# A change to a kernel

A Trainium2 kernel in Tile. Each change is traced through the code before it is run; then its result is given, and at the end why.

## The inputs

From the reference program:

~~~python
D_MODEL = 1024
BATCH = 1
SEQ = 256
DEPTH = 1
HEAD_DIM = 64
DA_HEADS = 4
DA_QK = DA_HEADS * 2 * HEAD_DIM
DA_V = DA_HEADS * 2 * HEAD_DIM
NA_HEADS = 8
NA_W = NA_HEADS * HEAD_DIM
GRID_W = 64
NA_ROWS = 8
NA_COLS = 16
Q_BLOCK = 128
D_FF = int(math.ceil(8 * D_MODEL / 3 / 256) * 256)
IN_COLS = 2 * DA_QK + DA_V + 3 * NA_W + 2 * D_MODEL
EPS = 1e-6
NEG = -1e30
MLA_HEADS = 8
MLA_NOPE_DIM = 64
MLA_ROPE_DIM = 32
MLA_QK_DIM = MLA_NOPE_DIM + MLA_ROPE_DIM
MLA_V_DIM = 64
MLA_WIDTH = MLA_HEADS * MLA_V_DIM
MLA_Q_RANK = 384
MLA_KV_RANK = 256
ROPE_THETA = 10000.0
GLA_HEADS = 4
GLA_DV = D_MODEL // 2
GLA_DK = GLA_DV // 2
GLA_HEAD_K = GLA_DK // GLA_HEADS
GLA_HEAD_V = GLA_DV // GLA_HEADS
GLA_GATE_RANK = 16
GLA_GATE_TAU = 16.0
GLA_CHUNK = 64
D_FF_2 = -(-8 * D_MODEL // (3 * 256)) * 256
NORM_EPS = 1e-6
IN_SIZES = (MLA_Q_RANK, MLA_KV_RANK, MLA_ROPE_DIM,
            GLA_DK, GLA_DK, GLA_DV, GLA_GATE_RANK, GLA_DV,
            D_MODEL, D_MODEL)
def setup_inputs(seed=0):
    out = dict(first_inputs(seed))
    for name, value in second_inputs(seed + 1).items():
        if name != "x":
            out[name + "_2"] = value
    return out
def setup_inputs(seed=0):
    import zlib
    import numpy as np
    out = dict(_drawn_inputs(seed))
    spreads = {}
    factors = {'subln_w': 3.056,
     'rpb': 2.714,
     'post_mix_w': 2.982,
     'pre_ffn_w': 3.124,
     'post_ffn_w': 4.538,
     'ln_mix_2': 6.456,
     'mla_norm_cq_2': 8.0,
     'mla_norm_ckv_2': 8.0,
     'gla_b_gate_2': 6.942,
     'gla_norm_2': 8.0,
     'ln_ffn_2': 16.566,
     'final_norm_2': 8.075}
    for name, (base, spread) in spreads.items():
        noise = np.random.default_rng([zlib.crc32(name.encode()), seed]).standard_normal(out[name].shape)
        drawn = base * np.exp(spread * noise) if base else spread * noise
        out[name] = __import__('jax').numpy.asarray(drawn.astype(out[name].dtype))
    for name, factor in factors.items():
        out[name] = (out[name] * factor).astype(out[name].dtype)
    return out
~~~

## The kernel

This version passes the check below. Parts that the changes do not touch are left out, as marked.

~~~python
from contextlib import ExitStack
import numpy as np
import concourse.bass as bass
import concourse.tile as tile
from concourse import mybir
from concourse.masks import make_identity
F32 = mybir.dt.float32
F32R = mybir.dt.float32r
BF16 = mybir.dt.bfloat16
I32 = mybir.dt.int32
U8 = mybir.dt.uint8
AF = mybir.ActivationFunctionType
ALU = mybir.AluOpType
AX = mybir.AxisListType
P = 128
D = 1024
S = 256
KD = D // P
EPS = 1e-6
NEG = -1e30
NFF = 11
P2 = 100
PR = 100
CH = 2048
LEVELS = (32, 16, 8, 4, 2, 1)
INV_FREQ = (
    1.0, 0.5623413324356079, 0.3162277638912201, 0.17782793939113617,
    0.10000000149011612, 0.05623412877321243, 0.03162277862429619, 0.017782794311642647,
    0.009999999776482582, 0.005623413249850273, 0.003162277862429619, 0.0017782794311642647,
    0.0010000000474974513, 0.000562341301701963, 0.0003162277862429619, 0.00017782794020604342,
)
def constants():
    p = np.arange(P)
    s = np.arange(S)
    dist = np.stack([-np.abs(t * P + p[:, None] - s[None, :]) for t in range(2)], axis=1)
# ... lines 36 to 45 left out
    for h in (64,) + LEVELS:
        same = (i // (2 * h)) == (j // (2 * h))
        masks.append(same & ((i // h) % 2 == 1) & ((j // h) % 2 == 0))
    masks.append(i == j)
    levels = np.stack(masks, axis=1).reshape(P, 8 * P)
    return {
# ... lines 52 to 57 left out
def body(tc, I, out, probe=None):
    nc = tc.nc
    V, A, G, T = nc.vector, nc.scalar, nc.gpsimd, nc.tensor
    ctx = ExitStack()
    with ctx:
        cst = ctx.enter_context(tc.tile_pool(name="cst", bufs=1))
        wp = ctx.enter_context(tc.tile_pool(name="wp", bufs=3))
        sb = ctx.enter_context(tc.tile_pool(name="sb", bufs=1))
        sm = ctx.enter_context(tc.tile_pool(name="sm", bufs=4))
        pp = ctx.enter_context(tc.tile_pool(name="pp", bufs=8, space=bass.MemoryType.PSUM))
        ctx.enter_context(tc.manual_schedule(engines={mybir.EngineType.PE}))
        uid = [0]
        def nm(s):
            uid[0] += 1
            return f"{s}_{uid[0]}"
        def bank():
            return pp.tile([P, 512], F32, tag="ps", name=nm("ps"))
        def acc():
            return bank(), bank()
        def small(shape, dt=F32):
            return sm.tile(list(shape), dt, tag=f"s{shape[-1]}_{len(shape)}", name=nm("s"), bufs=12 if shape[-1] == 1 else 6)
        def const(name, shape, dt=F32, bcast=False):
            t = cst.tile(list(shape), dt, tag=name, name=name)
            G.dma_start(out=t, in_=I[name].to_broadcast(list(shape)) if bcast else I[name])
            return t
        norm_w = {}
        def load_norm(name, src, eng=G):
            w = sb.tile([P, D], F32, tag="normw", name=nm("normw"), bufs=2)
            eng.dma_start(out=w, in_=src.to_broadcast([P, D]))
            norm_w[name] = w
        x = []
        for t in range(2):
            x.append(sb.tile([P, D], F32, tag="x", name=nm("x"), bufs=2))
        def load_x(t):
            for c in range(0, D, 512):
                nc.sync.dma_start(out=x[t][:, c:c + 512], in_=I["x"][0, t * P:(t + 1) * P, c:c + 512])
        load_x(0)
        load_norm("pre_mix", I["pre_mix_w"], nc.sync)
        one = cst.tile([P, 1], F32, tag="one", name="one")
        G.memset(one, 1.0)
        eps = cst.tile([P, 1], F32, tag="eps", name="eps")
        G.memset(eps, EPS)
        ident = cst.tile([P, P], F32, tag="ident", name="ident")
        make_identity(nc, ident)
        rows = cst.tile([32, P], F32, tag="rows", name="rows")
        G.memset(rows, 0.0)
# ... lines 104 to 107 left out
        col_of = {}
        for name, r0, n in layout:
            G.dma_start(out=rows[r0:r0 + n, :], in_=I[name].rearrange("o (r p) -> (o r) p", p=P))
            col_of[name] = r0
        cols = cst.tile([P, 32], F32, tag="cols", name="cols")
        halfcols = cst.tile([P, 32], F32, tag="halfcols", name="halfcols")
        subln = cst.tile([P, 1], F32, tag="subln", name="subln")
        def col(name, k=0):
            c = col_of[name] + k
            return cols[:, c:c + 1]
        def make_cols():
            cp = bank()
            T.transpose(cp[:, :32], rows, ident[:32, :32])
            V.tensor_copy(cols, cp[:, :32])
            V.tensor_scalar(out=halfcols, in0=cols, scalar1=0.5, scalar2=None, op0=ALU.mult)
            V.tensor_scalar(out=subln, in0=col("subln_w"), scalar1=1.0 - (0.8 - 0.6), scalar2=None, op0=ALU.mult)
        dist = const("c_dist", [P, 2, S])
        colmask = const("c_colmask", [P, 64])
        lv = sb.tile([P, 4, 64], F32, tag="ropet", name="lv")
        for i, name in enumerate(("lambda_q1", "lambda_k1", "lambda_q2", "lambda_k2")):
            G.dma_start(out=lv[:, i, :], in_=I[name].to_broadcast([P, 64]))
        neglam = cst.tile([P, 1], F32, tag="neglam", name="neglam")
        def make_lambda():
            lprod = cst.tile([P, 2, 64], F32, tag="lprod", name="lprod")
            lsum = cst.tile([P, 2], F32, tag="lsum", name="lsum")
            lexp = cst.tile([P, 2], F32, tag="lexp", name="lexp")
            for i in range(2):
                tc.keep_in_program_order(
                    V.tensor_tensor(lprod[:, i, :], lv[:, 2 * i, :], lv[:, 2 * i + 1, :], op=ALU.mult))
            V.tensor_reduce(out=lsum, in_=lprod, op=ALU.add, axis=AX.X)
            tc.keep_in_program_order(A.activation(out=lexp, in_=lsum, func=AF.Exp))
            V.tensor_tensor(neglam, lexp[:, 1:2], lexp[:, 0:1], op=ALU.subtract)
            V.tensor_scalar(out=neglam, in0=neglam, scalar1=0.8 - 0.6, scalar2=None, op0=ALU.subtract)
        rpb = I["rpb_r"]
        na_bias = []
        for hd, (tag, bufs) in enumerate([("at", 3)] * 3 + [("sog", 2)] * 2 + [("gq", 1), ("gk", 1), ("bc", 1)]):
            bias = sb.tile([P, 6, 64], F32, tag=tag, name=nm("nab"), bufs=bufs)
            for s in range(2):
                src = bass.AP(tensor=rpb.tensor, offset=hd * 465 + (5 - s) * 31 + 15 - 63, ap=[[1, 64], [31, 6], [1, 64]])
                G.dma_start(out=bias[s * 64:(s + 1) * 64], in_=src)
            na_bias.append(bias)
        for bias in na_bias:
            G.tensor_tensor(out=bias, in0=bias, in1=colmask.unsqueeze(1).to_broadcast([P, 6, 64]), op=ALU.add)
        load_norm("post_mix", I["post_mix_w"])
        rope_c = cst.tile([P, 2, 32], F32, tag="rope_c", name="rope_c")
        rope_s = cst.tile([P, 2, 32], F32, tag="rope_s", name="rope_s")
        levels = cst.tile([P, 8, P], U8, tag="levels", name="levels")
        late = {}
        def load_second():
            late["causal"] = const("c_causal", [P, S])
            late["inv"] = const("c_inv", [P, 16], bcast=True)
            late["pos"] = cst.tile([P, 2], I32, tag="pos", name="pos")
            G.dma_start(out=late["pos"], in_=I["positions_2"].rearrange("o (t p) -> p (o t)", p=P))
            late["w2"] = cst.tile([16, S], F32, tag="w2", name="w2")
            G.dma_start(out=late["w2"], in_=I["gla_w_gate2_2"][0])
            late["levels"] = sb.tile([P, 8 * P], F32, tag="xn", name="levels_f", bufs=2)
            G.dma_start(out=late["levels"], in_=I["c_levels"])
        def make_second():
            tc.keep_in_program_order(V.tensor_copy(levels.rearrange("p l i -> p (l i)"), late["levels"]))
            posf = cst.tile([P, 2], F32, tag="posf", name="posf")
            tc.keep_in_program_order(V.tensor_copy(posf, late["pos"]))
            halfpi = cst.tile([P, 1], F32, tag="halfpi", name="halfpi")
            G.memset(halfpi, float(np.pi / 2))
            ang = cst.tile([P, 2, 16], F32, tag="ang", name="ang")
            turns = cst.tile([P, 2, 16], F32, tag="turns", name="turns")
            step = cst.tile([P, 2, 16], F32, tag="step", name="step")
# ... lines 174 to 176 left out
            V.tensor_scalar(out=turns, in0=turns, scalar1=12582912.0, scalar2=None, op0=ALU.add)
            V.tensor_scalar(out=turns, in0=turns, scalar1=12582912.0, scalar2=None, op0=ALU.subtract)
            rest = 2 * np.pi
            for i in range(4):
                if i < 3:
                    e = np.floor(np.log2(rest)) - 7
                    part = float(np.floor(rest / 2.0 ** e) * 2.0 ** e)
                else:
                    part = float(np.float32(rest))
                rest -= part
                V.tensor_scalar(out=step, in0=turns, scalar1=part, scalar2=None, op0=ALU.mult)
                V.tensor_tensor(ang, ang, step, op=ALU.subtract)
            pi32 = float(np.nextafter(np.float32(np.pi), np.float32(0)))
            V.tensor_scalar(out=ang, in0=ang, scalar1=pi32, scalar2=-pi32, op0=ALU.min, op1=ALU.max)
            A.activation(out=rope_s[:, :, 16:32], in_=ang, func=AF.Sin)
            V.tensor_scalar(out=rope_s[:, :, 0:16], in0=rope_s[:, :, 16:32], scalar1=-1.0, scalar2=None, op0=ALU.mult)
            A.activation(out=step, in_=ang, func=AF.Abs)
            A.activation(out=rope_c[:, :, 0:16], in_=step, func=AF.Sin, scale=-1.0, bias=halfpi)
            V.tensor_copy(rope_c[:, :, 16:32], rope_c[:, :, 0:16])
        def weights(w, r0, nk, c0, n, cut, slots=None, by=None, pin=False, apart=False):
            hi_op, lo_eng = by or (A.copy, V)
            kept = tc.keep_in_program_order if pin else lambda i: i
            raw = wp.tile([P, CH], F32, tag="raw", name=nm("raw"), bufs=3)
            rv = raw[:, :nk * n].rearrange("p (k c) -> p k c", k=nk)
            ld = nk // 2 if apart else nk
            for k in range(0, nk, ld):
                nc.sync.dma_start(out=rv[:, k:k + ld, :], in_=w[0, r0 + k * P:r0 + (k + ld) * P, c0:c0 + n].rearrange(
                    "(k p) c -> p k c", p=P))
            if slots == "misc":
                tags = (("at", 3),) * 3 + (("sog", 2),) * 2 + (("gq", 1), ("gk", 1), ("bc", 1))
                rooms = [sb.tile([P, 512], F32R, tag=tag, name=nm("wm"), bufs=bufs) for tag, bufs in tags]
                for j in range(4):
                    rp = raw[:, j * 512:(j + 1) * 512]
                    kept(hi_op(rooms[j], rp))
                    kept(lo_eng.tensor_tensor(out=rooms[4 + j], in0=rp, in1=rooms[j].bitcast(F32), op=ALU.subtract))
                return lambda e, i, c, width: rooms[4 * e + 2 * i + c // 512]
            parts = []
            step = (nk + 1) // 2 if cut == "k" else n // 2 if cut == "c" else nk
            for o in range(0, n if cut == "c" else nk, step):
                if cut == "c":
                    rp = rv[:, :, o:o + step]
                else:
                    rp = rv[:, o:min(o + step, nk), :]
                kp, np_ = rp.shape[1], rp.shape[2]
                slot = slots[len(parts)] if slots else "w"
                if slot == "w":
                    pr = [wp.tile([P, CH // 2], F32R, tag=f"w{e}", name=nm(f"w{e}"), bufs=4) for e in "hl"]
                elif slot == "qk":
                    pr = [sb.tile([P, CH // 2], F32R, tag="qk", name=nm(f"w{e}"), bufs=4) for e in "hl"]
                else:
                    both = sb.tile([P, 2, CH // 2], F32R, tag=slot, name=nm("wb"), bufs=2 if slot == "soft" else 1)
                    pr = [both[:, 0], both[:, 1]]
                pr = [q[:, :kp * np_].rearrange("p (k c) -> p k c", k=kp) for q in pr]
                kept(hi_op(pr[0], rp))
                kept(lo_eng.tensor_tensor(out=pr[1], in0=rp, in1=pr[0].bitcast(F32), op=ALU.subtract))
                parts.append(pr)
            def get(e, i, c, width):
                if cut == "c":
                    return parts[c // step][e][:, i, c % step:c % step + width]
                return parts[i // step][e][:, i % step, c:c + width]
            return get
        def split(dst, src, sl, scale=None):
            hi, lo = dst
            if scale is None:
                A.copy(sl(hi), src)
                V.tensor_tensor(sl(lo), src, sl(hi).bitcast(F32), op=ALU.subtract)
            else:
                A.activation(out=sl(hi), in_=src, func=AF.Copy, scale=scale)
                V.scalar_tensor_tensor(out=sl(lo), in0=src, scalar=scale, in1=sl(hi).bitcast(F32),
                                       op0=ALU.mult, op1=ALU.subtract)
        def pair(k, tag, bufs=1, both=False):
            if both:
                t = sb.tile([P, 2, k, S], F32R, tag=tag, name=nm(tag), bufs=bufs)
                return t[:, 0], t[:, 1]
            one_tag = bufs > 2
            return tuple(sb.tile([P, k, S], F32R, tag=tag if one_tag else tag + e, name=nm(tag), bufs=bufs) for e in "hl")
        def passes(ks):
            return [(i, k, 0, b) for i, k in ks for b in range(2)] + [(i, k, 1, 0) for i, k in ks]
        def feat(o, w, c, x, ks, first=True, last=True):
            n = 0
            for i, k, a, b in passes(ks):
                T.matmul(o, w(a, i, c, P), x[b][:, k, :],
                         start=first and n == 0, stop=last and n == 3 * len(ks) - 1)
                n += 1
        def tok(o, x, t, w, c, n, ks, first=True, last=True):
            m = 0
            for i, k, a, b in passes(ks):
                T.matmul(o, x[a][:, k, t * P:(t + 1) * P], w(b, i, c, n),
                             start=first and m == 0, stop=last and m == 3 * len(ks) - 1)
                m += 1
        kk = [(k, k) for k in range(KD)]
        def newton(sd, vm):
            r0, q, r = small([P, 1]), small([P, 1]), small([P, 1])
            V.reciprocal(r0, sd)
            V.scalar_tensor_tensor(out=q, in0=r0, scalar=r0, in1=vm, op0=ALU.mult, op1=ALU.mult)
            V.scalar_tensor_tensor(out=r, in0=q, scalar=1.5, in1=r0, op0=ALU.add, op1=ALU.mult)
            return r
        def rstd_row(src, n):
            ss, sd, vm = small([P, 1]), small([P, 1]), small([P, 1])
            scr = sb.tile([P, 512], BF16, tag="scr", name=nm("scr"), bufs=1)
            A.activation(out=scr[:, :n], in_=src, func=AF.Square, accum_out=ss)
            A.activation(out=sd, in_=ss, func=AF.Sqrt, scale=1.0 / n, bias=eps)
            V.tensor_scalar(out=vm, in0=ss, scalar1=-0.5 / n, scalar2=-0.5 * EPS, op0=ALU.mult, op1=ALU.add)
            return newton(sd, vm)
        def square_sums(ss, src, width, n):
            scr = sb.tile([P, width, n], F32, tag="scr", name=nm("scr"), bufs=1)
            A.activation(out=scr.rearrange("p h e -> p (h e)"), in_=src, func=AF.Square)
            V.tensor_reduce(out=ss, in_=scr, op=ALU.add, axis=AX.X)
        def rsqrt(ss, width, n):
# ... lines 286 to 299 left out
            return y
        def transposed(srcs, t, dst, k0, scale=None, part=P, cuts=False):
            step = 2 if cuts else len(srcs)
            for o in range(0, len(srcs), step):
                b = bank()
                n = min(step, len(srcs) - o)
                for j in range(n):
                    T.transpose(b[:part, j * P:(j + 1) * P], srcs[o + j], ident)
                split(dst, b[:part, :n * P].rearrange("p (j q) -> p j q", j=n),
                      lambda d: d[:part, k0 + o:k0 + o + n, t * P:(t + 1) * P], scale)
        def scaled_rstd(dst, src, w, n):
            sa, sc = small([P, 1]), small([P, 1])
            b0, bm, vm = small([P, 1]), small([P, 1]), small([P, 1])
            sd = small([P, 1])
            for a, acc_ in zip(src, (sa, sc)):
                scr = sb.tile([P, 512], BF16, tag="scr", name=nm("scr"), bufs=1)
                A.activation(out=scr, in_=a, func=AF.Square, accum_out=acc_)
            V.tensor_tensor(dst[0], src[0], w[0], op=ALU.mult)
            V.tensor_scalar(out=b0, in0=sa, scalar1=1.0 / n, scalar2=EPS, op0=ALU.mult, op1=ALU.add)
            V.tensor_scalar(out=bm, in0=sa, scalar1=-0.5 / n, scalar2=-0.5 * EPS, op0=ALU.mult, op1=ALU.add)
            V.tensor_tensor(dst[1], src[1], w[1], op=ALU.mult)
            A.activation(out=sd, in_=sc, func=AF.Sqrt, scale=1.0 / n, bias=b0)
            V.scalar_tensor_tensor(out=vm, in0=sc, scalar=-0.5 / n, in1=bm, op0=ALU.mult, op1=ALU.add)
            return newton(sd, vm)
        def halves(a):
            return [a[:, 0:512], a[:, 512:1024]]
        def norm_to(xt, w, t, dst):
            xn = sb.tile([P, D], F32, tag="xn", name=nm("xn"), bufs=2)
            r = scaled_rstd(halves(xn), halves(xt), halves(w), D)
            for g, a in enumerate(halves(xn)):
                V.tensor_scalar(out=a, in0=a, scalar1=r, scalar2=None, op0=ALU.mult)
                transposed([a[:, j * P:(j + 1) * P] for j in range(4)], t, dst, 4 * g, cuts=g == 0)
        def first_norm(xt, w, t, dst):
            sa, sc, b0, sd, ss, vm = (small([P, 1]) for _ in range(6))
            for a, acc_ in zip(halves(xt), (sa, sc)):
                scr = sb.tile([P, 512], BF16, tag="scr", name=nm("scr"), bufs=1)
                A.activation(out=scr, in_=a, func=AF.Square, accum_out=acc_)
            V.tensor_scalar(out=b0, in0=sa, scalar1=1.0 / D, scalar2=EPS, op0=ALU.mult, op1=ALU.add)
            A.activation(out=sd, in_=sc, func=AF.Sqrt, scale=1.0 / D, bias=b0)
            V.tensor_scalar(out=vm, in0=sc, scalar1=1.0 / D, scalar2=b0, op0=ALU.mult, op1=ALU.add)
            V.tensor_scalar(out=vm, in0=vm, scalar1=-0.5, scalar2=None, op0=ALU.mult)
            r = newton(sd, vm)
            xn = sb.tile([P, D], F32, tag="xn", name=nm("xn"), bufs=2)
            for g, (a, b, c) in enumerate(zip(halves(xn), halves(xt), halves(w))):
                V.scalar_tensor_tensor(out=a, in0=b, scalar=r, in1=c, op0=ALU.mult, op1=ALU.mult)
                transposed([a[:, j * P:(j + 1) * P] for j in range(4)], t, dst, 4 * g, cuts=g == 0)
        def add_normed(o, w, xt):
            on = sb.tile([P, D], F32, tag="xn", name=nm("xn"), bufs=2)
            r = scaled_rstd(halves(on), o, halves(w), D)
            for a, b in zip(halves(on), halves(xt)):
                V.scalar_tensor_tensor(out=b, in0=a, scalar=r, in1=b, op0=ALU.mult, op1=ALU.add)
            return xt
        def add_plain(o, xt):
            for g, b in enumerate(halves(xt)):
                V.tensor_tensor(b, o[g], b, op=ALU.add)
            return xt
        root = cst.tile([P, 1], F32, tag="root", name="root")
        def ready_root(after):
            A.activation(out=root, in_=after, func=AF.Square)
            A.activation(out=root, in_=root, func=AF.Sqrt)
        def down(accs, x, w, first, last, tiles=(0, 1)):
            for t in tiles:
                for h in range(2):
                    tok(accs[t][h], x, t, w, h * 512, 512, [(0, 0), (1, 1)], first, last)
        DOWN_SLOTS = (("gate0", "gate1"), ("soft", "soft"), ("qk", "qk"))
        def finish(accs, pend):
            n = len(pend) - 1
            order = [(0, h, i) for i in range(n + 1) for h in range(2)] + [(1, 0, 0), (1, 1, 0)]
            order += [(1, h, i) for h in range(2) for i in range(1, n + 1)]
            for t, h, i in order:
                a, d = pend[i]
                tok(accs[t][h], a, t, d, h * 512, 512, [(0, 0), (1, 1)], False, i == n)
        BY = ((A.copy, V), (A.copy, G))
        BX = ((A.copy, V), (V.tensor_copy, G))
        def start_weights(w, c0, n):
            return [weights(w, 512 * q, 4, c0, n, "k", by=BX[q], pin=True) for q in range(2)]
        def next_weights(w, c0, n):
            return [weights(w, 512 * q, 4, c0, n, "k", (s, s), by=BY[q], pin=True)
                    for q, s in enumerate(("qk", "soft"))]
        def ffn(prep, wg, wu, wd, hooks={}):
            h = pair(KD, "h")
            accs = []
            ah = sb.tile([P, 4, S], F32R, tag="va", name=nm("ah"))
            al = sb.tile([P, 4, S], F32R, tag="vb", name=nm("al"))
            g = start_weights(wg, 0, 512)
            def down_weights(i):
                return weights(wd, i * S, 2, 0, D, "k", "misc" if i == NFF - 1 else DOWN_SLOTS[i % 3], pin=i < 2)
            sils, gu = [], []
            for t in range(2):
                prep(t, h)
                if not t:
                    u = next_weights(wu, 0, 512)
                gu.append((bank(), bank()))
                for o, w in zip(gu[t], (g, u)):
                    for q in range(2):
                        tok(o, h, t, w[q], 0, 512, [(i, 4 * q + i) for i in range(4)], q == 0, q == 1)
            for gb, ub in gu:
                sil = sb.tile([P, 512], F32, tag="sil", name=nm("sil"), bufs=3)
                tc.keep_in_program_order(A.activation(out=sil, in_=gb, func=AF.Silu))
                V.tensor_tensor(sil, sil, ub, op=ALU.mult)
                sils.append(sil)
            pend = [((ah[:, 2 * i:2 * i + 2], al[:, 2 * i:2 * i + 2]), i) for i in range(2)]
            for i in range(2, NFF):
                if i in hooks:
                    hooks[i]()
                g = weights(wg, 0, KD, i * S, S, "c")
                u = weights(wu, 0, KD, i * S, S, "c")
                gb, ub = bank(), bank()
                for o, w in ((gb, g), (ub, u)):
                    for c in range(2):
                        feat(o[:, c * S:(c + 1) * S], w, c * P, h, kk)
                    if i == 2 and o is gb:
                        for t in range(2):
                            transposed([sils[t][:, j * P:(j + 1) * P] for j in range(4)], t, (ah, al), 0)
                if i < NFF - 2:
                    if not accs:
                        accs = [acc(), acc()]
                    for a, j in pend:
                        down(accs, a, down_weights(j), first=j == 0, last=False)
                    pend = []
                sil = sb.tile([P, 512], F32, tag="sil", name=nm("sil"), bufs=3)
                with tc.high_priority(offset=P2):
                    A.activation(out=sil, in_=gb, func=AF.Silu)
                    V.tensor_tensor(sil, sil, ub, op=ALU.mult)
                if i == NFF - 3:
                    a = (sb.tile([P, 2, S], F32R, tag="va", name=nm("ah")), sb.tile([P, 2, S], F32R, tag="vb", name=nm("al")))
                else:
                    a = pair(2, "act", bufs=2)
                with tc.high_priority(offset=P2):
                    split(a, sil.rearrange("p (k q) -> p k q", k=2), lambda d: d)
                pend.append((a, i))
            ready_root(a[0].bitcast(F32)[:, 0, 0:1])
            finish(accs, [(a, down_weights(j)) for a, j in pend])
            return accs
        pool_of_work = []
        def fill(n):
            while n and pool_of_work:
                try:
                    next(pool_of_work[0])
                    n -= 1
                except StopIteration:
                    pool_of_work.pop(0)
        def proj_feat(w, c0, n, x, evac):
            ahead = weights(w, 0, KD, c0, S, "c")
            for c in range(c0, c0 + n, S):
                wt = ahead
                if c + S < c0 + n:
                    ahead = weights(w, 0, KD, c + S, S, "c")
                b = bank()
                for j in range(2):
                    feat(b[:, j * S:(j + 1) * S], wt, j * P, x, kk)
                    if j == 1:
                        evac((c - c0) // P, b)
                    yield
        def proj_tok(w, c0, n, x, accs, half):
            for g in range(2):
                wt = weights(w, 4 * P * g, 4, c0, n, "k")
                for t in range(2):
                    tok(accs[t][half][:, :n], x, t, wt, 0, n, [(i, 4 * g + i) for i in range(4)],
                        first=g == 0, last=g == 1)
                    yield
        def run(gen):
            for _ in gen:
                pass
        A.activation(out=root, in_=one, func=AF.Sqrt)
        w_in = I["w_in"]
        h = pair(KD, "h")
        accv = [[bank(), None], [bank(), None]]
        wv = [weights(w_in, 0, 4, 1024, 512, "k", apart=True)]
        load_x(1)
        wv.append(weights(w_in, 512, 4, 1024, 512, "k", apart=True))
        for t in range(2):
            first_norm(x[t], norm_w["pre_mix"], t, h)
            for q in range(2):
                tok(accv[t][0], h, t, wv[q], 0, 512, [(i, 4 * q + i) for i in range(4)], q == 0, q == 1)
        if probe:
            probe("h", h[0].bitcast(F32)); probe("h_l", h[1].bitcast(F32))
        qk = {}
        for name in ("qa", "ka", "qb", "kb"):
            qk[name] = sb.tile([P, 4, S], F32, tag="qk", name=name, bufs=4)
        slopes = [2.0 ** (-2.0 * (i + 1)) for i in range(4)]
        def evac_qa(c, b):
            for j in range(2):
                V.tensor_scalar(out=qk["qa"][:, c + j, :], in0=b[:, j * S:(j + 1) * S],
                                scalar1=0.125 / slopes[c + j], scalar2=None, op0=ALU.mult)
        def evac_to(name, scale):
            def f(c, b):
                V.tensor_scalar(out=qk[name][:, c:c + 2, :], in0=b.rearrange("p (k q) -> p k q", k=2),
                                scalar1=scale, scalar2=None, op0=ALU.mult)
            return f
        run(proj_feat(w_in, 0, 512, h, evac_qa))
        make_cols()
        run(proj_feat(w_in, 512, 512, h, evac_to("ka", 1.0)))
        for t in range(2):
            accv[t][1] = bank()
        run(proj_tok(w_in, 2560, 512, h, accv, 1))
        va = sb.tile([P, 2, 512], F32, tag="va", name="va")
        vb = sb.tile([P, 2, 512], F32, tag="vb", name="vb")
        for t in range(2):
            A.copy(va[:, t, :], accv[t][0])
        make_lambda()
        slope_t = cst.tile([P, 4, 2], F32, tag="slope_t", name="slope_t")
# ... lines 502 to 504 left out
        def diff_scores(t):
            e = sb.tile([P, 4, 2, S], F32, tag="soft", name=nm("soft"), bufs=2)
            m = small([P, 4, 2])
            for hp in range(2):
                for c in range(2):
                    b = bank()
                    for j in range(2):
                        T.matmul(b[:, j * S:(j + 1) * S], qk["qa"][c * 64:(c + 1) * 64, 2 * hp + j, t * P:(t + 1) * P],
                                 qk["ka"][c * 64:(c + 1) * 64, 2 * hp + j, :], start=True, stop=True)
                    for j in range(2):
                        hd = 2 * hp + j
# ... lines 516 to 521 left out
            for hd in range(4):
                for c in range(2):
                    A.activation(out=e[:, hd, c, :], in_=e[:, hd, c, :], func=AF.Exp, scale=slopes[hd],
                                 bias=nm_[:, hd, c:c + 1], accum_out=l[:, hd, c:c + 1])
            rl = small([P, 4, 2])
# ... lines 527 to 534 left out
        def blocks(srcs):
            b = bank()
            for j, s in enumerate(srcs):
                T.transpose(b[:, j * P:(j + 1) * P], s, ident)
            pt = sb.tile([P, 512], F32, tag="pt", name=nm("pt"), bufs=3)
            A.copy(pt, b)
            return pt
        def diff_values(t):
            o = bank()
            pts = []
            for hg in range(2):
                pts.append(blocks([pda[t][:, 2 * hg + j // 2, 0, (j % 2) * P:(j % 2 + 1) * P] for j in range(4)]))
            fill(1)
            for hd in range(4):
# ... lines 549 to 552 left out
            on = sb.tile([P, 4, P], F32, tag="on", name=nm("on"), bufs=2)
# ... lines 554 to 561 left out
        def near_scores(heads):
            if not eb:
                for _ in range(2):
                    eb.append(sb.tile([P, 8, S], F32, tag="soft", name=nm("soft"), bufs=2))
                    lb.append(small([P, 8]))
                    mb.append(small([P, 8]))
            for hd in heads:
                c = (hd % 2) * 64
                b = bank()
                for t in range(2):
                    T.matmul(b[:, t * S:(t + 1) * S], qk["qb"][c:c + 64, hd // 2, t * P:(t + 1) * P],
                             qk["kb"][c:c + 64, hd // 2, :], start=True, stop=True)
                for t in range(2):
                    V.tensor_tensor_reduce(out=eb[t][:, hd, :].rearrange("p (r c) -> p r c", r=4),
# ... lines 576 to 579 left out
        def exps(e, m, scale):
            nm_ = small([P, 8])
            V.tensor_scalar(out=nm_, in0=m, scalar1=-scale, scalar2=None, op0=ALU.mult)
            l = small([P, 8])
            for hd in range(8):
                A.activation(out=e[:, hd, :], in_=e[:, hd, :], func=AF.Exp, scale=scale,
                             bias=nm_[:, hd:hd + 1], accum_out=l[:, hd:hd + 1])
            r = small([P, 8])
            V.reciprocal(r, l)
            return r
        def values(e, r, nkt, v):
# ... lines 591 to 593 left out
            def step(hg):
                pts[hg] = blocks([e[:, (4 * hg + j) // nkt, (4 * hg + j) % nkt * P:((4 * hg + j) % nkt + 1) * P]
                                  for j in range(4)])
            def use(hg):
                for j in range(4):
                    hd, kt = (4 * hg + j) // nkt, (4 * hg + j) % nkt
                    T.matmul(o[:, hd * 64:(hd + 1) * 64], pts[hg][:, j * P:(j + 1) * P],
                             v(kt, hd), start=kt == 0, stop=kt == nkt - 1)
# ... lines 602 to 610 left out
            on = sb.tile([P, 4, P], F32, tag="on", name=nm("on"), bufs=2)
# ... lines 612 to 614 left out
        def spread(on, t, y, scale=None):
            transposed([on[:, j, :] for j in range(4)], t, y, 0, scale)
        gates = [sb.tile([P, KD, S], F32, tag=f"gate{i}", name=f"gate{i}") for i in range(2)]
        def evac_gate(i, bias, gates):
            k0 = col_of["b_gate"] + i * KD
            def f(c, b):
                if bias:
                    for j in range(2):
                        A.activation(out=gates[i][:, c + j, :], in_=b[:, j * S:(j + 1) * S], func=AF.Tanh,
                                     scale=0.5, bias=halfcols[:, k0 + c + j:k0 + c + j + 1])
                else:
                    A.activation(out=gates[i][:, c:c + 2, :], in_=b.rearrange("p (k q) -> p k q", k=2),
                                 func=AF.Tanh, scale=0.5)
            return f
# ... lines 629 to 665 left out
        def merge(wa, wb, wo, xa, xb, gates):
# ... lines 667 to 670 left out
            for cc in range(2):
                a, bw = ahead
                for pr in range(2):
# ... lines 674 to 676 left out
                    for i, (o, w, y) in enumerate(((ab, a, xa), (bb, bw, xb))):
# ... lines 678 to 681 left out
                        mi = sb.tile([P, 512], F32, tag="sil", name=nm("mg"), bufs=3)
# ... lines 683 to 686 left out
                    mp = pair(2, "act", bufs=2) if k < 6 else (
                        sb.tile([P, 2, S], F32R, tag="va", name=nm("ah")), sb.tile([P, 2, S], F32R, tag="vb", name=nm("al")))
# ... lines 689 to 702 left out
        def after_mix(t, h):
            with tc.high_priority(offset=PR):
                add_normed(accs[t], norm_w["post_mix"], x[t])
                norm_to(x[t], norm_w["pre_ffn"], t, h)
            if probe:
                probe(f"x1_{t}", x[t])
# ... lines 709 to 711 left out
        w_in = I["w_in_2"]
# ... lines 713 to 729 left out
        kr = cst.tile([P, 2, 32], F32, tag="kr", name="kr")
        krt = cst.tile([P, 2, 32], F32, tag="krt", name="krt")
        def rope(dst, tmp, src, t, heads):
            ct = rope_c[:, t, :].unsqueeze(1).to_broadcast([P, heads, 32])
            s1 = rope_s[:, t, 0:16].unsqueeze(1).to_broadcast([P, heads, 16])
            s2 = rope_s[:, t, 16:32].unsqueeze(1).to_broadcast([P, heads, 16])
            V.tensor_tensor(tmp, src, ct, op=ALU.mult)
            V.tensor_tensor(dst[:, :, 0:16], src[:, :, 16:32], s1, op=ALU.mult)
            V.tensor_tensor(dst[:, :, 16:32], src[:, :, 0:16], s2, op=ALU.mult)
            V.tensor_tensor(dst, dst, tmp, op=ALU.add)
        gq = sb.tile([P, 2, S], F32, tag="gq", name="gq")
        gk = sb.tile([P, 2, S], F32, tag="gk", name="gk")
        def evac_g(dst, scale):
            def f(c, b):
                V.tensor_scalar(out=dst.rearrange("p k q -> p (k q)"), in0=b, scalar1=scale, scalar2=None, op0=ALU.mult)
            return f
        gates = [sb.tile([P, KD, S], F32, tag=f"gate{i}", name=f"gate2{i}") for i in range(2)]
# ... lines 747 to 750 left out
        def low_rank(t):
            cs = sb.tile([P, D], F32, tag="xn", name=nm("xn"), bufs=2)
            r = rstd_row(accc[t][0][:, :384], 384)
            V.tensor_scalar(out=cs[:, :384], in0=accc[t][0][:, :384], scalar1=r, scalar2=None, op0=ALU.mult)
            r = rstd_row(accc[t][1][:, :256], 256)
            V.tensor_scalar(out=cs[:, 384:640], in0=accc[t][1][:, :256], scalar1=r, scalar2=None, op0=ALU.mult)
            return cs
        def low_rank_T(t, cs):
            for dst, name, n, c0 in ((cqT, "mla_norm_cq_2", 3, 0), (ckvT, "mla_norm_ckv_2", 2, 384)):
                b = bank()
                for k in range(n):
                    T.transpose(b[:, k * P:(k + 1) * P], cs[:, c0 + k * P:c0 + (k + 1) * P], ident)
                for k in range(n):
                    split(dst, b[:, k * P:(k + 1) * P], lambda d: d[:, k, t * P:(t + 1) * P], col(name, k))
# ... lines 765 to 773 left out
        qc = sb.tile([P, 2, 8, 96], F32, tag="soft", name="qc", bufs=2)
        kc = sb.tile([P, 2, 8, 96], F32, tag="soft", name="kc", bufs=2)
        vc = sb.tile([P, 2, 8, 64], F32, tag="va", name="vc")
        for g in range(2):
            wt = weights(I["mla_w_uq_2"], 0, 3, g * 384, 384, "k")
            for t in range(2):
# ... lines 780 to 783 left out
                tmp = sb.tile([P, 4, 32], F32, tag="ropet", name=nm("ropet"))
# ... lines 785 to 797 left out
        glr = cst.tile([P, 2, 16], F32, tag="glr", name="glr")
# ... lines 799 to 801 left out
        sog = [sb.tile([P, 512], F32, tag="sog", name=nm("sog"), bufs=2) for _ in range(2)]
# ... lines 803 to 806 left out
        qT = [sb.tile([P, 4, S], F32, tag="qk", name=nm("qT"), bufs=4) for _ in range(2)]
        kT = [sb.tile([P, 4, S], F32, tag="qk", name=nm("kT"), bufs=4) for _ in range(2)]
        def heads_T(t):
            for src, dst in ((qc[:, t], qT), (kc[:, t], kT)):
                for g in range(2):
                    b = bank()
                    for j in range(4):
                        T.transpose(b[:96, j * P:(j + 1) * P], src[:, 4 * g + j, :], ident)
                    (A.copy if g else V.tensor_copy)(dst[g][:96, :, t * P:(t + 1) * P],
                                                     b[:96, :].rearrange("p (j q) -> p j q", j=4))
# ... lines 817 to 820 left out
        glrT = cst.tile([16, S], F32, tag="glrT", name="glrT")
# ... lines 822 to 826 left out
        za = sb.tile([P, 2, S], F32, tag="sil", name="za", bufs=3)
        zn = sb.tile([P, 2, S], F32, tag="sil", name="zn", bufs=3)
# ... lines 829 to 832 left out
        A.activation(out=za, in_=za, func=AF.Exp, scale=-1.0)
        A.activation(out=za, in_=za, func=AF.Ln, bias=one)
        V.tensor_tensor(zn, zn, za, op=ALU.subtract)
        bc = sb.tile([P, 2, S], F32, tag="bc", name="bc")
        scanm = sb.tile([P, 8, 64], F32, tag="sil", name="scanm", bufs=3)
        G.memset(scanm, 1.0)
        G.memset(scanm[:, :, 0:1], 0.0)
        V.tensor_tensor_scan(out=bc.rearrange("p k q -> p (k q)"), data0=scanm.rearrange("p c e -> p (c e)"),
                             data1=zn.rearrange("p k q -> p (k q)"), initial=0.0, op0=ALU.mult, op1=ALU.add)
# ... lines 842 to 845 left out
        vg = sb.tile([P, 2, 512], F32, tag="vb", name="vg")
# ... lines 847 to 849 left out
        scale = 96.0 ** -0.5
        def latent_scores(t):
            nk = (t + 1) * P
            e = sb.tile([P, 8, nk], F32, tag="soft", name=nm("soft"), bufs=2)
# ... lines 854 to 867 left out
        ITAU = 1.0 / 16.0
        shp = "p k q -> p (k q)"
        at = [sb.tile([P, 4, P], F32, tag="at", name=nm("at"), bufs=3) for _ in range(2)]
# ... lines 871 to 873 left out
        last = sb.tile([P, 2, 4, 64], F32, tag="lastd", name="lastd")
        def fac():
            return sb.tile([P, 2, S], F32, tag="sil", name=nm("fac"), bufs=3)
        def mix_tile():
            return sb.tile([P, 2, S], F32, tag="acth", name=nm("mt"), bufs=2)
        def gram(left, right, pr):
            b = bank()
            ps = slice(pr * 64, (pr + 1) * 64)
            for tt in range(2):
                for hp in range(2):
                    tq = slice(tt * P, (tt + 1) * P)
                    T.matmul(b[:, (2 * tt + hp) * P:(2 * tt + hp + 1) * P], left[ps, hp, tq], right[ps, hp, tq],
                             start=True, stop=True)
            return b.rearrange("p (h i) -> p h i", h=4)
# ... lines 888 to 902 left out
        def level(H, m):
            for pr in range(2):
                bw = gram(m, m, pr) if H else gram(gk, gq, pr)
                li = (64,) + LEVELS + (0,)
                V.copy_predicated(at[pr], levels[:, li.index(H), :].unsqueeze(1).to_broadcast([P, 4, P]), bw)
        def across():
            f = fac()
            fv = f.rearrange("p k (c e) -> p k c e", e=64)
            G.tensor_tensor(out=fv[:, :, 0, :], in0=last[:, :, 0, :], in1=bv[:, :, 1, 63:64].to_broadcast([P, 2, 64]), op=ALU.add)
            G.tensor_copy(fv[:, :, 1, :], last[:, :, 1, :])
            G.tensor_copy(fv[:, :, 2, :], bv[:, :, 2, :])
            G.tensor_tensor(out=fv[:, :, 3, :], in0=bv[:, :, 3, :], in1=bv[:, :, 2, 63:64].to_broadcast([P, 2, 64]), op=ALU.add)
            A.activation(out=f, in_=f, func=AF.Exp, scale=ITAU)
            m = mix_tile()
            G.tensor_tensor(out=m[:, :, 0:P], in0=gk[:, :, 0:P], in1=f[:, :, 0:P], op=ALU.mult)
            G.tensor_tensor(out=m[:, :, P:S], in0=gq[:, :, P:S], in1=f[:, :, P:S], op=ALU.mult)
            return m
        def across_scores(m):
            ao = sb.tile([P, 4, P], F32, tag="at", name=nm("at"), bufs=3)
            for pr in range(2):
                b = bank()
                ps = slice(pr * 64, (pr + 1) * 64)
                for hp in range(2):
                    T.matmul(b[:, hp * P:(hp + 1) * P], m[ps, hp, 0:P], m[ps, hp, P:S], start=True, stop=True)
                A.copy(ao[:, 2 * pr:2 * pr + 2, :], b[:, :S].rearrange("p (h i) -> p h i", h=2))
            return ao
        G.tensor_tensor(out=last, in0=bv[:, :, :, 63:64].to_broadcast([P, 2, 4, 64]), in1=bv, op=ALU.subtract)
        latent_scores(0)
        m64 = factors(64)
# ... lines 932 to 942 left out
        vcf = lambda kt, hd: vc[:, kt, hd, :]
        for n, H in enumerate(seq):
            mnext = factors(seq[n + 1]) if n + 1 < len(seq) else across()
            fill(1)
            if n == 1:
# ... lines 948 to 961 left out
        for t in range(2):
            o = bank()
            for hd in range(4):
                vh = slice(hd * P, (hd + 1) * P)
                if t:
                    T.matmul(o[:, vh], ao[:, 2 * (hd % 2) + hd // 2, :], vg[:, 0, vh], start=True, stop=False)
                T.matmul(o[:, vh], at[hd % 2][:, 2 * t + hd // 2, :], vg[:, t, vh], start=t == 0, stop=True)
            square_sums(ss[:, 4 * t:4 * t + 4], o, 4, P)
            on = sb.tile([P, 4, P], F32, tag="on", name=nm("on"), bufs=2)
            V.tensor_tensor(on.rearrange("p h e -> p (h e)"), o, sog[t], op=ALU.mult)
            gl.append(on)
        with tc.high_priority(offset=PR):
            r = rsqrt(ss, 8, P)
            for t in range(2):
# ... lines 976 to 986 left out
        accs3 = merge(I["mla_w_o_2"], I["gla_w_o_2"], I["w_out_2"], ya, yb, gates)
        def after_mix_2(t, h):
            with tc.high_priority(offset=PR):
                add_plain(accs3[t], x[t])
                norm_to(x[t], norm_w["ln_ffn"], t, h)
            if probe:
                probe(f"x3_{t}", x[t])
        accs4 = ffn(after_mix_2, I["ffn_w_gate_2"], I["ffn_w_up_2"], I["ffn_w_down_2"])
        for t in range(2):
            add_plain(accs4[t], x[t])
            y = sb.tile([P, D], F32, tag="xn", name=nm("xn"), bufs=2)
            r = scaled_rstd(halves(y), halves(x[t]), halves(norm_w["final"]), D)
            for g, a in enumerate(halves(y)):
                V.tensor_scalar(out=a, in0=a, scalar1=r, scalar2=None, op0=ALU.mult)
                nc.sync.dma_start(out=out[0, t * P:(t + 1) * P, g * 512:(g + 1) * 512], in_=a)
_OUTS = [((1, 256, 1024), "float32")]
def arrays_of(inputs):
    arrays = {}
    for name, a in inputs.items():
        a = np.asarray(a)
        if name == "positions_2":
            a = np.ascontiguousarray(a, dtype=np.int32)
        elif name == "rpb":
            name, a = "rpb_r", np.ascontiguousarray(a[0, :, :, ::-1])
        elif name == "final_norm_2":
            a = a.reshape(1, -1)
        arrays[name] = np.ascontiguousarray(a)
    arrays.update(constants())
    return arrays
def kernel(**inputs):
    import concourse.bacc as bacc
    from concourse.bass_utils import run_bass_kernel_spmd
    nc = bacc.Bacc("TRN2", target_bir_lowering=False, num_devices=1)
    arrays, aps = {}, {}
    for name, a in arrays_of(inputs).items():
        arrays[f"in_{name}_dram"] = a
        aps[name] = nc.dram_tensor(f"in_{name}_dram", a.shape, mybir.dt.from_np(a.dtype), kind="ExternalInput").ap()
    shape, dtype = _OUTS[0]
    out = nc.dram_tensor("out_0_dram", shape, mybir.dt.from_np(np.dtype(dtype)), kind="ExternalOutput").ap()
    with tile.TileContext(nc) as tc:
        body(tc, aps, out)
    r = run_bass_kernel_spmd(nc, [arrays], core_ids=[0])
    return r.results[0]["out_0_dram"]
~~~

## The check

Each version is built for the chip and then run in the instruction-level simulator with its race detector on. The run must end, and the outputs must be finite and agree with the reference within bounds. A version can fail by a data race, a semaphore race, a deadlock, NaN or inf, wrong values, a read of memory that it has not written, or a refusal by the build. The simulator fills memory that was never written with NaN and refuses most reads of bytes that still belong to an earlier tile. Tile gives a tile its slot at its first write; tiles of one tag take their slots in the order in which the code first writes them, while other ready work may be reordered; a deadlock over slots is found when the kernel is built.

## Change 1, to the kernel above

~~~diff
--- before.py
+++ after.py
@@ -20,6 +20,8 @@
 NEG = -1e30
 NFF = 11
 P2 = 100
+WARM = 30
+ORD = 1
 PR = 100
 CH = 2048
 LEVELS = (32, 16, 8, 4, 2, 1)
@@ -193,12 +195,12 @@
             A.activation(out=step, in_=ang, func=AF.Abs)
             A.activation(out=rope_c[:, :, 0:16], in_=step, func=AF.Sin, scale=-1.0, bias=halfpi)
             V.tensor_copy(rope_c[:, :, 16:32], rope_c[:, :, 0:16])
-        def weights(w, r0, nk, c0, n, cut, slots=None, by=None, pin=False, apart=False):
+        def weights(w, r0, nk, c0, n, cut, slots=None, by=None, pin=False, later=None):
             hi_op, lo_eng = by or (A.copy, V)
             kept = tc.keep_in_program_order if pin else lambda i: i
             raw = wp.tile([P, CH], F32, tag="raw", name=nm("raw"), bufs=3)
             rv = raw[:, :nk * n].rearrange("p (k c) -> p k c", k=nk)
-            ld = nk // 2 if apart else nk
+            ld = nk // 2 if later is not None else nk
             for k in range(0, nk, ld):
                 nc.sync.dma_start(out=rv[:, k:k + ld, :], in_=w[0, r0 + k * P:r0 + (k + ld) * P, c0:c0 + n].rearrange(
                     "(k p) c -> p k c", p=P))
@@ -227,8 +229,13 @@
                     both = sb.tile([P, 2, CH // 2], F32R, tag=slot, name=nm("wb"), bufs=2 if slot == "soft" else 1)
                     pr = [both[:, 0], both[:, 1]]
                 pr = [q[:, :kp * np_].rearrange("p (k c) -> p k c", k=kp) for q in pr]
-                kept(hi_op(pr[0], rp))
-                kept(lo_eng.tensor_tensor(out=pr[1], in0=rp, in1=pr[0].bitcast(F32), op=ALU.subtract))
+                def parted(pr=pr, rp=rp):
+                    kept(hi_op(pr[0], rp))
+                    kept(lo_eng.tensor_tensor(out=pr[1], in0=rp, in1=pr[0].bitcast(F32), op=ALU.subtract))
+                if later is None:
+                    parted()
+                else:
+                    later.append(parted)
                 parts.append(pr)
             def get(e, i, c, width):
                 if cut == "c":
@@ -329,7 +336,7 @@
             for g, a in enumerate(halves(xn)):
                 V.tensor_scalar(out=a, in0=a, scalar1=r, scalar2=None, op0=ALU.mult)
                 transposed([a[:, j * P:(j + 1) * P] for j in range(4)], t, dst, 4 * g, cuts=g == 0)
-        def first_norm(xt, w, t, dst):
+        def first_norm(xt, w):
             sa, sc, b0, sd, ss, vm = (small([P, 1]) for _ in range(6))
             for a, acc_ in zip(halves(xt), (sa, sc)):
                 scr = sb.tile([P, 512], BF16, tag="scr", name=nm("scr"), bufs=1)
@@ -340,9 +347,9 @@
             V.tensor_scalar(out=vm, in0=vm, scalar1=-0.5, scalar2=None, op0=ALU.mult)
             r = newton(sd, vm)
             xn = sb.tile([P, D], F32, tag="xn", name=nm("xn"), bufs=2)
-            for g, (a, b, c) in enumerate(zip(halves(xn), halves(xt), halves(w))):
+            for a, b, c in zip(halves(xn), halves(xt), halves(w)):
                 V.scalar_tensor_tensor(out=a, in0=b, scalar=r, in1=c, op0=ALU.mult, op1=ALU.mult)
-                transposed([a[:, j * P:(j + 1) * P] for j in range(4)], t, dst, 4 * g, cuts=g == 0)
+            return xn
         def add_normed(o, w, xt):
             on = sb.tile([P, D], F32, tag="xn", name=nm("xn"), bufs=2)
             r = scaled_rstd(halves(on), o, halves(w), D)
@@ -461,17 +468,35 @@
         def run(gen):
             for _ in gen:
                 pass
-        A.activation(out=root, in_=one, func=AF.Sqrt)
         w_in = I["w_in"]
         h = pair(KD, "h")
+        warm = bank()
+        for _ in range(WARM):
+            T.transpose(warm[:, :P], ident, ident)
         accv = [[bank(), None], [bank(), None]]
-        wv = [weights(w_in, 0, 4, 1024, 512, "k", apart=True)]
-        load_x(1)
-        wv.append(weights(w_in, 512, 4, 1024, 512, "k", apart=True))
-        for t in range(2):
-            first_norm(x[t], norm_w["pre_mix"], t, h)
-            for q in range(2):
-                tok(accv[t][0], h, t, wv[q], 0, 512, [(i, 4 * q + i) for i in range(4)], q == 0, q == 1)
+        with tc.manual_schedule(engines={mybir.EngineType.Activation, mybir.EngineType.DVE}):
+            A.activation(out=root, in_=one, func=AF.Sqrt)
+            splits = []
+            wv = [weights(w_in, 0, 4, 1024, 512, "k", later=splits)]
+            load_x(1)
+            wv.append(weights(w_in, 512, 4, 1024, 512, "k", later=splits))
+            for t in range(2):
+                xn = first_norm(x[t], norm_w["pre_mix"])
+                if not t:
+                    splits.pop(0)()
+                for g in range(2):
+                    transposed([xn[:, (4 * g + j) * P:(4 * g + j + 1) * P] for j in range(4)], t, h, 4 * g, cuts=g == 0)
+                if not t:
+                    splits.pop(0)()
+                for q in range(2):
+                    tok(accv[t][0], h, t, wv[q], 0, 512, [(i, 4 * q + i) for i in range(4)], q == 0, q == 1)
+                if not t and ORD:
+                    for f in splits:
+                        f()
+                    splits = []
+            if splits:
+                    for f in splits:
+                        f()
         if probe:
             probe("h", h[0].bitcast(F32)); probe("h_l", h[1].bitcast(F32))
         qk = {}
~~~

### Trace

1. The diff, hunk by hunk.
 - Constants: `WARM = 30`, `ORD = 1`.
 - `weights`: `apart` becomes `later=None`; the load is halved when `later is not None`.
 - `weights`, parts: the two split instructions go into a closure `parted(pr=pr, rp=rp)`, either run at once or appended to `later`. For the two `wv` calls it touches tags `wh`, `wl` (bufs=4) and `raw` (bufs=3).
 - `first_norm`: loses `t, dst`, no longer transposes, and returns `xn` (tag `xn`, bufs=2).
 - Start of the first mixer: 30 transposes into a new PSUM bank `warm`; a nested `manual_schedule` for Activation and DVE; a list `splits`; closures popped between norm, transposes and `tok`; the leftovers flushed after the `tok` loop of t=0.

2. Do the constants and the renamed parameter resolve everywhere? `WARM` and `ORD` are module names read only in the new block. The only printed callers that used `apart=True` were the two `wv` calls, and both now pass `later=splits`. Every other printed call leaves `later` at None and, unless `slots` is "misc", runs `parted()` in place. Some callers lie in the left-out lines and are not judged here.

3. Is the test `later is not None` right for an empty list? `splits = []` is falsy, but the test compares with None, so `ld = nk // 2 = 2`. The loop `for k in range(0, 4, 2)` gives loads of rows 0-1 and 2-3 of `rv`, each [128, 2, 512]. Together they cover the 2048 columns of `raw`, the same transfers as before.

4. Does a closure capture the wrong part? `def parted(pr=pr, rp=rp)` binds at definition, after `pr = [q[:, :kp * np_]...]`. `hi_op` and `lo_eng` are per call of `weights`, both (A.copy, V). Late binding is closed by the default arguments.

5. How many closures are there, and in what order? With nk=4 and cut "k", `step = (4 + 1) // 2 = 2`, and `range(0, 4, 2)` makes two parts. Call one (r0=0) appends W0p0 and W0p1. Call two (r0=512) appends W1p0 and W1p1. So `splits` = [W0p0, W0p1, W1p0, W1p1]. That makes four `wh` and four `wl` tiles against bufs=4 each, so there is room for all. Two raw tiles fit bufs=3.

6. The 30 warm-up transposes: `T.transpose(warm[:, :P], ident, ident)` reads `ident`, written by `make_identity(nc, ident)` earlier in the program. The output is fp32 [128, 128] in one bank, legal for TensorE. Nothing reads `warm`, so no reader can be wrong. `warm` is one of eight `ps` slots and its accessors all precede `accv`'s matmuls on PE. The Trainium skill's PSUM page says that matmuls start and complete in program order, so the repeated overwrites of one bank raise no ordering question within TensorE.

7. `first_norm` now: the two squares, `b0`, `sd`, `vm`, `newton`, then two `scalar_tensor_tensor` into the halves of `xn`, and `return xn`. `eps` and `one` were set with `G.memset` before. The transposes later slice `xn[:, (4 * g + j) * P:(4 * g + j + 1) * P]`: g=0 gives columns 0-511, g=1 gives 512-1023. The destinations are `4 * g`, so all eight k of `h` are written for each t. Two `xn` tiles fit bufs=2.

8. Can the fixed Activation and DVE order lock up on small tiles? Each norm takes six tiles plus three in `newton`, 18 in all over 12 slots of the `[P, 1]` tag. The fourth tile of t=1 reuses the slot of `sa` of t=0, whose last reader (`b0`) comes earlier on DVE. No instruction of t=0 depends on one of t=1, so no cycle forms there.

9. PSUM in the same stretch: `transposed(..., cuts=True)` at g=0 uses two banks, g=1 one. With `warm` and `accv[0][0]` that is five for t=0. Each transpose bank is read by its own `split` (A.copy, then V) emitted right after it, so banks come free in order.

10. Now the pops against the reads, t=0:
 - `first_norm(x[0], ...)`;
 - `splits.pop(0)()` runs W0p0;
 - transposes for g=0, 1;
 - `splits.pop(0)()` runs W0p1; `splits` = [W1p0, W1p1];
 - `tok(accv[0][0], h, 0, wv[0], ...)` with q=0: `get` returns `parts[i // 2][e]` for i=0..3, that is W0p0 and W0p1, both written. Good.
 - `tok(accv[0][0], h, 0, wv[1], ...)` with q=1: `w(b, i, c, n)` for i=0..3 returns the tiles of W1p0 and W1p1, hi and lo.

11. Who writes W1p0 and W1p1 before that read? The only writers are the `hi_op` and `lo_eng.tensor_tensor` inside `parted`. For wv[1] these stand in `splits`, and the next thing to call them is `if not t and ORD: for f in splits: f()`, placed after the `for q` loop. So the 12 matmuls of q=1 at t=0 are emitted before any instruction writes their moving operand.

12. Could Tile turn the order round? Dependencies come from the access history in program order: a read emitted before the write has no producer to wait for, and the later write is ordered after the read, as a write-after-read. PE is under `manual_schedule` from the top of `body`, so those matmuls also hold their place on TensorE. Nothing orders them after the splits; the right values cannot arrive.

13. Could the slots hold something usable by chance? `wh` and `wl` have four slots; W0p0 and W0p1 are the first two tiles of each tag, and the wv[1] tiles the third and fourth. No printed code before this writes either tag. A tile gets its slot at its first write, so at this read the tile has no slot, or its bytes are memory never filled. With the slot given only by the later split, a builder might stop on it in its own way; the underlying fault remains a read before the write.

14. t=1 for completeness: `splits = []` after the flush, so W1 is written before `tok` of t=1, and the final `if splits:` does nothing. Only t=0, q=1 is affected: rows 0-127 of the value projection, half its contraction. `accv[0][0]` is copied to `va` and used in attention, so the bad data would reach the output.

15. Ranking. The read of wv[1]'s parts before their writes is certain on every schedule and comes first, early in the kernel. A NaN in `accv[0][0]` and then in the output would only follow from it. A refusal or deadlock at the build over a tile without a slot is the other way the same fault might surface. The forecast is a read of never-written memory.

Verdict before the run: it reads memory that it has not written, or goes out of bounds (chance of passing: 3 in 100).

### Result

The version read memory that it had not written, or went out of bounds.

~~~text
RuntimeError: Attempt to read data for sbuf tensor wh_24_196 (id: 41) accessed memory that's uninitialized
~~~

## Trying a fix

Steps 10 and 11 found this. Counting the `nm` calls puts `raw_23` in the second `wv` call, so `wh_24` is the high tile of W1p0; 196 and id 41 are the tools' numbering. The two remaining closures must run before `tok` with q=1.

~~~diff
--- before.py
+++ after.py
@@ -490,4 +490,6 @@
                     splits.pop(0)()
                 for q in range(2):
+                    while q and splits:
+                        splits.pop(0)()
                     tok(accv[t][0], h, t, wv[q], 0, 512, [(i, 4 * q + i) for i in range(4)], q == 0, q == 1)
                 if not t and ORD:
~~~

At t=0 W1p0 and W1p1 are now split between `tok` with q=0 and q=1, so all four parts precede their reads; later flushes find an empty list. Four `wh` and four `wl` tiles fit bufs=4, and the splits need only `raw_23`, not PE. The remaining risk is a lock or race in the fixed Activation and DVE order, or in left-out lines, that the first fault hid. Chance of passing: 88 in 100.

The patched version passed the check.

The run confirms that both parts of `wv[1]` are written before the q=1 `tok` at t=0; the patched version was not run on a chip. The patch cures the fault and keeps the warm-up, both fixed orders and the deferral. It leaves the two later flushes idle and `ORD` without effect, so they could go. The try's count to `wh_24` guesses that the left-out lines make no `nm` call, which it does not say. Its "not PE" holds of the operands of the splits only: in the fixed orders they stand behind the splits of the t=0 transposes, which wait for earlier work on PE, and that closes no cycle.

## Why change 1 failed

Deciding rule: dependencies follow the order in which the code writes instructions, so a read emitted before the write of its operand does not wait for that write; the run bears this out. Before the change `weights` issued both split instructions of each part inside the call, and both calls stood ahead of the t loop.

A chip would be harmed too (not run): the q=1 product would use whatever bytes lie in those slots, half the contraction for the first 128 tokens, and `va` carries it on.

The trace in hindsight. The forecast before the first run was right, and steps 10 and 11 decided it. Of the twelve matmuls, eight take the high activation half and four the low.

Step 8 is false in "18 in all over 12 slots" and "The fourth tile of t=1 reuses the slot of `sa`". `first_norm` never writes `ss`, and a tile takes its slot at its first write, so each norm uses eight slots, 16 in all, and the thirteenth is the fifth tile written at t=1, `vm`. Its conclusion that no cycle forms is unaffected, and the patched version was built and ran to its end.

The result settles step 13's doubt: the build gave a program and the simulator refused the read.

To carry over. When writes are turned into deferred closures, list every closure against the first read of the tile it fills, in emission order, and include every trip of an inner loop that reads several tiles.
